# Half-step FFN, stick-breaking attention, second half-step FFN and final norm

A Trainium2 kernel in raw Bass, and a series of changes to it. Each change is traced through the code, then its result is given.

The kernel keeps the hidden state `h` on chip and takes it through `norm` and `ffn`, `norm` and eight attention heads, `norm` and `ffn` again, and a last row scaling. Each operand of `product` is split into a float32r high half and a low half, and three of their cross products are added in PSUM. The sync engine loads weights, the scalar engine makes high halves and activations, GpSimd and the vector engine make low halves, and the tensor engine multiplies. The buffers of the phases share columns of one `scratch` and one `work` tensor. Only semaphore counts such as `lo`, `grouped`, `evacuated` and `a_split` order the engines, and inside loops most of their thresholds are computed from the loop index.

## The inputs

The reference program's inputs, by name, type and shape:

~~~text
x: float32 [1, 1024, 1024]
meta_tokens: float32 [16, 1024]
ffn1_norm: float32 [1, 1024]
ffn1_w_in: float32 [1, 1024, 5632]
ffn1_w_out: float32 [1, 2816, 1024]
mix_norm: float32 [1, 1024]
ffn2_norm: float32 [1, 1024]
ffn2_w_in: float32 [1, 1024, 5632]
ffn2_w_out: float32 [1, 2816, 1024]
sb_w_qkv: float32 [1, 1024, 3072]
sb_w_o: float32 [1, 1024, 1024]
diff_w_qkv: float32 [0, 1024, 3072]
diff_lambda: float32 [0, 4, 128]
diff_subln: float32 [0, 256]
diff_w_o: float32 [0, 1024, 1024]
swa_w_qkv: float32 [0, 1024, 1280]
swa_sinks: float32 [0, 16]
swa_w_o: float32 [0, 1024, 1024]
final_norm: float32 [1024]
~~~

## The kernel

This version passes the check below. Parts that the changes do not touch are left out, as marked.

~~~python
from contextlib import ExitStack
import concourse.bass as bass
from concourse import mybir
F32 = mybir.dt.float32
F32R = mybir.dt.float32r
ALU = mybir.AluOpType
ACT = mybir.ActivationFunctionType
P = 128
BANK = 512
FRAMES, META, D_MODEL = 1024, 16, 1024
TOKENS = FRAMES + META
KT = D_MODEL // P
D_FF = 2816
FF_PAIRS = D_FF // (2 * P)
HEADS = 8
EPS = 1e-5
Q_SCALE = float(P) ** -0.5
NEG = -1e30
ALL_CHUNKS = [(0, 348), (348, 348), (696, 344)]
FRAME_CHUNKS = [(0, BANK), (BANK, BANK)]
META_TILE = FRAMES // P
def attention_steps():
    steps = []
    for chunk in (1, 0):
        q_begin, q_end = chunk * BANK, (chunk + 1) * BANK
        for tile in range(q_end // P - 1, -1, -1):
            first = min(max(tile * P, q_begin), q_end - 2 * P)
            mask = None if tile * P < q_begin else P - (tile * P - first)
            steps.append((chunk, tile, first, q_end - first, mask))
        steps.append((chunk, META_TILE, q_begin, BANK, None))
    return steps
STEPS = attention_steps()
S = len(STEPS)
COMPLETIONS = sum(tile != META_TILE for _, tile, _, _, _ in STEPS)
LAST_OF_CHUNK = {chunk: max(t for t in range(S) if STEPS[t][0] == chunk) for chunk in (0, 1)}
SLOTS = S + 3
G_V, G_Q1, G_K, G_VT, G_Q0, G_O = 0, 3, 4, 7, 10, 11
GROUPS_FIRST, GROUPS = 11, 27
VT_GROUPS = [(0, 4), (4, 8), (8, 9)]
Q0_SLOTS = 4
def o_groups(slot, place):
    if slot < Q0_SLOTS:
        return []
    if slot < Q0_SLOTS + 4:
        return [2 * (slot - Q0_SLOTS) + place]
    return [8 + slot - 8] if place == 1 and slot < 16 else []
def group_base(h):
    return 0 if isinstance(h, int) and h == 0 else GROUPS * h - (GROUPS - GROUPS_FIRST)
def completions_before(t):
    return sum(STEPS[s][1] != META_TILE for s in range(t))
def wait(engine, semaphore, value):
    if isinstance(value, int) and value <= 0:
        return
    engine.wait_ge(semaphore, value)
def build(nc, x, meta, gains_in, w1_in, w1_out, w2_in, w2_out, w_qkv, w_o, g_final, out):
    ctx = ExitStack()
    with ctx:
        def sbuf(name, shape, dtype):
            return ctx.enter_context(nc.sbuf_tensor(name, shape, dtype))
        def sem(name):
            return ctx.enter_context(nc.semaphore(name))
# ... lines 62 to 75 left out
        psum = ctx.enter_context(nc.psum_tensor("psum", [P, 8, BANK], F32))
        def piece(arena, at, *dims):
            size = 1
            for n in dims:
                size *= n
            flat = arena[:, at:at + size]
            if len(dims) == 2:
                return flat.rearrange("p (a b) -> p a b", a=dims[0])
            if len(dims) == 3:
                return flat.rearrange("p (a b c) -> p a b c", a=dims[0], b=dims[1])
            return flat
        x_tiles = piece(scratch, 4096, 4, D_MODEL)
        sq = piece(scratch, 4096, 3, BANK)
        rstd = piece(scratch, 5632, 2, BANK)
        un = piece(scratch, 6656, 3, BANK)
        stage_g = piece(scratch, 0, KT, 2 * P)
        stage_u = piece(scratch, 2048, KT, 2 * P)
        stage_d = piece(scratch, 4096, 2, D_MODEL)
        silu_g = piece(scratch, 6144, 2, BANK)
        hidden = piece(scratch, 7168, 2, BANK)
        stage_a = piece(scratch, 0, 2, D_MODEL)
        zs = piece(scratch, 2048, 4, BANK)
        sp = piece(scratch, 4096, 3, BANK)
        wf = piece(scratch, 5632, 2, BANK)
        v_t = piece(scratch, 6656, TOKENS)
        out_tiles = piece(scratch, 0, 4, D_MODEL)
        gain_row = piece(scratch, 4096, D_MODEL)
        square_out = piece(scratch, 6144, 2, BANK)
        wg = piece(work, 0, 2, KT, 2 * P)
        wu = piece(work, 4096, 2, KT, 2 * P)
        wd = piece(work, 8192, 2, 2, D_MODEL)
        hid_hi = piece(work, 12288, 2, TOKENS)
        hid_lo = piece(work, 14368, 2, TOKENS)
        wq = piece(work, 0, 2, KT, P)
        w_kv = piece(work, 2048, 2, KT, P)
        wo = piece(work, 4096, 2, D_MODEL)
        q = piece(work, 6144, 2, FRAMES)
        k = piece(work, 8192, 2, TOKENS)
# ... lines 114 to 127 left out
        ffns = [{name: sem(f"ffn{n}_{name}") for name in
                 ("g_loaded", "u_loaded", "d_loaded", "g_hi", "u_hi", "d_hi", "g_split", "u_split",
                  "d_split", "gate", "up", "silu", "hidden", "hid_hi", "hid_lo", "down", "added")}
                for n in range(2)]
        a_loaded = [sem(f"a_loaded{i}") for i in range(2)]
# ... lines 133 to 162 left out
        CONSTANTS = 8
        NORM_BANK = 3
        def attention_over(engine):
            engine.wait_ge(evacuated, GROUPS_FIRST + GROUPS * (HEADS - 1) + 16)
        def ffn_over(engine, n):
            chunks = len(ALL_CHUNKS) if n == 0 else len(FRAME_CHUNKS)
            engine.wait_ge(ffns[n]["added"], FF_PAIRS * chunks * KT)
        def norm_over(engine, n):
            engine.wait_ge(norms[n]["lo"], KT * (len(FRAME_CHUNKS) if n == 2 else len(ALL_CHUNKS)))
        block = ctx.enter_context(nc.Block())
        @block.sync
        def _(sp_eng):
            def load_x(t):
                rows = META if t == META_TILE else P
                src = meta[:, :] if t == META_TILE else x[t * P:(t + 1) * P, :]
                if t >= 4:
                    sp_eng.wait_ge(x_transposed, t - 3)
                sp_eng.dma_start(x_tiles[0:rows, t % 4, :], src).then_inc(x_loaded[t % 4], 16)
            def ffn_sources(n, i):
                w_in, w_out = (w1_in, w1_out) if n == 0 else (w2_in, w2_out)
                gate = w_in[:, bass.ds(i * (2 * P), 2 * P)].rearrange("(k p) f -> p k f", p=P)
                up = w_in[:, bass.ds((i + FF_PAIRS) * (2 * P), 2 * P)].rearrange("(k p) f -> p k f", p=P)
                down = w_out[bass.ds(i * (2 * P), 2 * P), :].rearrange("(t p) d -> p t d", p=P)
                return gate, up, down
            def ffn_rest(n):
                s = ffns[n]
                with sp_eng.Fori(1, FF_PAIRS) as i:
                    gate, up, down = ffn_sources(n, i)
                    sp_eng.wait_ge(s["g_split"], i)
                    sp_eng.dma_start(stage_g, gate).then_inc(s["g_loaded"], 16)
                    sp_eng.wait_ge(s["u_split"], i)
                    sp_eng.dma_start(stage_u, up).then_inc(s["u_loaded"], 16)
                    sp_eng.wait_ge(s["d_split"], i)
                    sp_eng.dma_start(stage_d, down).then_inc(s["d_loaded"], 16)
            for t in range(4):
                load_x(t)
            gate, up, down = ffn_sources(0, 0)
            sp_eng.dma_start(stage_g, gate).then_inc(ffns[0]["g_loaded"], 16)
            for t in range(4, 9):
                load_x(t)
            sp_eng.dma_start(stage_u, up).then_inc(ffns[0]["u_loaded"], 16)
            sp_eng.dma_start(gains[:], gains_in[:, :, :]).then_inc(gains_loaded, 16)
            sp_eng.wait_ge(norms[0]["lo"], len(ALL_CHUNKS) * KT)
            sp_eng.dma_start(stage_d, down).then_inc(ffns[0]["d_loaded"], 16)
            ffn_rest(0)
            def load_a(unit, kind, head):
                slot = unit[0] % 2
                if kind == 3:
                    src = w_o[bass.ds(head * P, P), :]
                else:
                    src = w_qkv[:, bass.ds((head + kind * HEADS) * P, P)].rearrange("(k p) f -> p k f", p=P)
                dst = stage_a[:, slot, :]
                if kind != 3:
                    dst = dst.rearrange("p (k f) -> p k f", k=KT)
                wait(sp_eng, a_split, unit[0] - 1 + 4 * unit[1])
                sp_eng.dma_start(dst, src).then_inc(a_loaded[slot], 16)
            sp_eng.wait_ge(ffns[0]["g_split"], FF_PAIRS)
            load_a((0, 0), 2, 0)
            load_a((1, 0), 0, 0)
            load_a((2, 0), 1, 0)
            with sp_eng.Fori(0, HEADS - 1) as hd:
                load_a((3, hd), 2, hd + 1)
                load_a((4, hd), 0, hd + 1)
                load_a((5, hd), 3, hd)
                load_a((6, hd), 1, hd + 1)
            load_a((3, HEADS - 1), 3, HEADS - 1)
            attention_over(sp_eng)
            gate, up, down = ffn_sources(1, 0)
            sp_eng.dma_start(stage_g, gate).then_inc(ffns[1]["g_loaded"], 16)
            sp_eng.dma_start(stage_u, up).then_inc(ffns[1]["u_loaded"], 16)
            sp_eng.wait_ge(norms[2]["lo"], len(FRAME_CHUNKS) * KT)
            sp_eng.dma_start(stage_d, down).then_inc(ffns[1]["d_loaded"], 16)
            ffn_rest(1)
            sp_eng.wait_ge(ffns[1]["d_split"], FF_PAIRS)
            sp_eng.dma_start(gain_row, g_final.rearrange("(a n) -> a n", a=1).to_broadcast([P, D_MODEL]))\
                .then_inc(gain_loaded, 16)
            for t in range(FRAMES // P):
                sp_eng.wait_ge(out_scaled, 2 * (t + 1))
                sp_eng.dma_start(out[t * P:(t + 1) * P, :], out_tiles[:, t % 4, :]).then_inc(out_stored[t % 4], 16)
            for slot in range(4):
                sp_eng.wait_ge(out_stored[slot], 16 * (FRAMES // P // 4))
        @block.gpsimd
        def _(pool):
# ... lines 246 to 259 left out
            def ffn(n):
                s = ffns[n]
                def split_gate_up(turn):
                    pool.wait_ge(s["g_hi"], turn + 1)
                    nc.gpsimd.tensor_tensor(wg[:, 1], stage_g, wg[:, 0].bitcast(F32), ALU.subtract)\
                        .then_inc(s["g_split"], 1)
                    pool.wait_ge(s["u_hi"], turn + 1)
                    nc.gpsimd.tensor_tensor(wu[:, 1], stage_u, wu[:, 0].bitcast(F32), ALU.subtract)\
                        .then_inc(s["u_split"], 1)
                def split_down(turn):
                    pool.wait_ge(s["d_hi"], turn + 1)
                    nc.gpsimd.tensor_tensor(wd[:, 1], stage_d, wd[:, 0].bitcast(F32), ALU.subtract)\
                        .then_inc(s["d_split"], 1)
                split_gate_up(0)
                with pool.Fori(0, FF_PAIRS - 1) as i:
                    split_down(i)
                    split_gate_up(i + 1)
                split_down(FF_PAIRS - 1)
            ffn(0)
            def split_weights(unit, kind):
                dst = (wq, w_kv, w_kv, wo)[kind]
                src = stage_a[:, unit[0] % 2, :]
                if kind != 3:
                    src = src.rearrange("p (k f) -> p k f", k=KT)
                pool.wait_ge(a_hi, unit[0] + 1 + 4 * unit[1])
                nc.gpsimd.tensor_tensor(dst[:, 1], src, dst[:, 0].bitcast(F32), ALU.subtract)\
                    .then_inc(a_split, 1)
            def head(hd, last):
                for s in range(SLOTS):
                    if s < S:
                        n, rows = STEPS[s][3], META if STEPS[s][1] == META_TILE else P
                        pool.wait_ge(sp_hi_done, S * hd + s + 1)
                        nc.gpsimd.tensor_tensor(sp_lo[0:rows, s % 2, 0:n], sp[0:rows, s % 3, 0:n],
                                                sp_hi[0:rows, s % 2, 0:n].bitcast(F32), ALU.subtract)\
                            .then_inc(sp_lo_done, 1)
                    if 2 <= s < S + 2:
                        t = s - 2
                        n, rows = STEPS[t][3], META if STEPS[t][1] == META_TILE else P
                        pool.wait_ge(w_hi_done, S * hd + t + 1)
                        nc.gpsimd.tensor_tensor(w_lo[0:rows, t % 2, 0:n], wf[0:rows, t % 2, 0:n],
                                                w_hi[0:rows, t % 2, 0:n].bitcast(F32), ALU.subtract)\
                            .then_inc(w_lo_done, 1)
                    if s == 5 and not last:
                        split_weights((3, hd), 2)
                    if s == 7 and not last:
                        split_weights((4, hd), 0)
                if last:
                    split_weights((3, hd), 3)
                else:
                    split_weights((5, hd), 3)
                    split_weights((6, hd), 1)
            split_weights((0, 0), 2)
            split_weights((1, 0), 0)
            split_weights((2, 0), 1)
            with pool.Fori(0, HEADS - 1) as hd:
                head(hd, last=False)
            head(HEADS - 1, last=True)
            ffn(1)
        @block.scalar
        def _(act):
            for t in range(9):
                cols = META if t == META_TILE else P
                act.wait_ge(x_transposed, t + 1)
                b = (2 * t + 1) % 8
                src = psum[:, b, :].rearrange("p (k c) -> p k c", k=4)[:, :, 0:cols]
                nc.scalar.activation(h[:, 4:8, t * P:t * P + cols], src, ACT.Copy).then_inc(h_high, 1)
            def norm(n, chunks, meanwhile):
                s = norms[n]
                def square(c, kt):
                    m, (at, cols) = c * KT + kt, chunks[c]
                    wait(act, s["summed"], m - 2)
                    nc.scalar.activation(sq[:, m % 3, 0:cols], h[:, kt, at:at + cols], ACT.Square)\
                        .then_inc(s["squared"], 1)
                def root(c):
                    cols = chunks[c][1]
                    act.wait_ge(s["summed"], KT * (c + 1))
                    if c >= 2:
                        act.wait_ge(s["un"], KT * (c - 1))
                    nc.scalar.activation(rstd[:, c % 2, 0:cols], psum[:, NORM_BANK + c, 0:cols], ACT.Sqrt,
                                         scale=1.0 / D_MODEL, bias=eps[:, 0:1]).then_inc(s["root"], 1)
                def hi(c, kt):
                    m, (at, cols) = c * KT + kt, chunks[c]
                    act.wait_ge(s["un"], m + 1)
                    nc.scalar.activation(u_hi[:, kt, at:at + cols], un[:, m % 3, 0:cols], ACT.Copy)\
                        .then_inc(s["hi"], 1)
                for c in (0, 1):
                    for kt in range(KT):
                        square(c, kt)
                meanwhile()
                root(0)
                for kt in range(KT):
                    if len(chunks) > 2:
                        square(2, kt)
                    hi(0, kt)
                for c in range(1, len(chunks)):
                    root(c)
                    for kt in range(KT):
                        hi(c, kt)
                norm_over(act, n)
            def split_gate_up(n, turn):
                s = ffns[n]
                act.wait_ge(s["g_loaded"], 16 * turn + 16)
                nc.scalar.activation(wg[:, 0], stage_g, ACT.Copy).then_inc(s["g_hi"], 1)
                act.wait_ge(s["u_loaded"], 16 * turn + 16)
                nc.scalar.activation(wu[:, 0], stage_u, ACT.Copy).then_inc(s["u_hi"], 1)
            def ffn(n, chunks):
                s = ffns[n]
                per_turn = 2 * len(chunks)
                def turn(i, last):
                    for c, (at, cols) in enumerate(chunks):
                        for ft in range(2):
                            m = 2 * c + ft
                            act.wait_ge(s["gate"], per_turn * i + m + 1)
                            nc.scalar.activation(silu_g[:, m % 2, 0:cols], psum[:, 2 * (m % 2), 0:cols], ACT.Silu)\
                                .then_inc(s["silu"], 1)
                            act.wait_ge(s["hidden"], per_turn * i + m + 1)
                            nc.scalar.activation(hid_hi[:, ft, at:at + cols], hidden[:, m % 2, 0:cols], ACT.Copy)\
                                .then_inc(s["hid_hi"], 1)
                            if m == 0:
                                act.wait_ge(s["d_loaded"], 16 * i + 16)
                                nc.scalar.activation(wd[:, 0], stage_d, ACT.Copy).then_inc(s["d_hi"], 1)
                    if not last:
                        split_gate_up(n, i + 1)
                with act.Fori(0, FF_PAIRS - 1) as i:
                    turn(i, last=False)
                turn(FF_PAIRS - 1, last=True)
            act.wait_ge(h_low, 9)
            act.wait_ge(h_high, 9)
            act.wait_ge(eps_set, 1)
            norm(0, ALL_CHUNKS, lambda: split_gate_up(0, 0))
            ffn(0, ALL_CHUNKS)
            def split_weights(unit, kind):
                dst = (wq, w_kv, w_kv, wo)[kind]
                index = unit[0] + 4 * unit[1]
                src = stage_a[:, unit[0] % 2, :]
                if kind != 3:
                    src = src.rearrange("p (k f) -> p k f", k=KT)
                act.wait_ge(a_loaded[unit[0] % 2], 16 * (unit[0] // 2 + 1) + 32 * unit[1])
                nc.scalar.activation(dst[:, 0], src, ACT.Copy).then_inc(a_hi, 1)
            def head(hd, first, last):
                base = group_base(hd)
                def group_ready(g):
                    act.wait_ge(grouped, base + g + 1)
                group_ready(G_V + 2)
                split_weights((2, 0) if first else (6, hd - 1), 1)
                group_ready(G_Q1)
                nc.scalar.activation(q[:, 0, BANK:], psum[:, 6 + G_Q1 % 2, :], ACT.Copy, scale=Q_SCALE)\
                    .then_inc(proj_hi, 1)
                for c, (at, cols) in enumerate(ALL_CHUNKS):
                    group_ready(G_K + c)
                    nc.scalar.activation(k[:, 0, at:at + cols], psum[:, 6 + (G_K + c) % 2, 0:cols], ACT.Copy)\
                        .then_inc(proj_hi, 1)
                for c, (t0, t1) in enumerate(VT_GROUPS):
                    rows = META if t0 == META_TILE else P
                    group_ready(G_VT + c)
                    src = psum[0:rows, 6 + (G_VT + c) % 2, 0:(t1 - t0) * P].rearrange("p (t d) -> p t d", d=P)
                    nc.scalar.activation(v[0:rows, 0, t0:t1, :], src, ACT.Copy).then_inc(proj_hi, 1)
                for s in range(SLOTS):
                    if s < S:
                        _, tile, _, n, _ = STEPS[s]
                        rows = META if tile == META_TILE else P
                        z, z_sb, e = psum[0:rows, s % 2, 0:n], zs[0:rows, s % 4, 0:n], sp[0:rows, s % 3, 0:n]
                        act.wait_ge(scored, S * hd + s + 1)
                        wait(act, w_done, S * hd + (s - 3 if s >= 4 else 0))
                        nc.scalar.activation(z_sb, z, ACT.Copy).then_inc(z_read, 1)
                        wait(act, sp_lo_done, S * hd + (s - 2 if s >= 3 else 0))
                        nc.scalar.activation(e, z, ACT.Abs).then_inc(z_read, 1)
                        act.wait_ge(z_read, 2 * (S * hd + s + 1))
                        nc.scalar.activation(e, e, ACT.Exp, scale=-1.0).then_inc(exped, 1)
                        act.wait_ge(exped, S * hd + s + 1)
                        nc.scalar.activation(e, e, ACT.Ln, bias=1.0).then_inc(logged, 1)
                    if 2 <= s < S + 2:
                        t = s - 2
                        n, rows = STEPS[t][3], META if STEPS[t][1] == META_TILE else P
                        act.wait_ge(logw_done, S * hd + t + 1)
                        wait(act, w_lo_done, S * hd + (t - 1 if t >= 2 else 0))
                        nc.scalar.activation(wf[0:rows, t % 2, 0:n], zs[0:rows, t % 4, 0:n], ACT.Exp)\
                            .then_inc(w_done, 1)
                    if s == Q0_SLOTS - 1:
                        group_ready(G_Q0)
                        nc.scalar.activation(q[:, 0, 0:BANK], psum[:, 6 + G_Q0 % 2, :], ACT.Copy, scale=Q_SCALE)\
                            .then_inc(proj_hi, 1)
                    if s == 5 and not last:
                        split_weights((3, hd), 2)
                    if s == 7 and not last:
                        split_weights((4, hd), 0)
                    for chunk, slot in ((1, LAST_OF_CHUNK[1] + 4), (0, SLOTS - 1)):
                        if s == slot:
                            act.wait_ge(weighed, S * hd + LAST_OF_CHUNK[chunk] + 1)
                            nc.scalar.activation(o[:, 0, chunk * BANK:(chunk + 1) * BANK], psum[:, 4 + chunk, :],
                                                 ACT.Copy).then_inc(o_hi_done, 1)
                if not first:
                    group_ready(GROUPS - 1)
                split_weights((3, hd) if last else (5, hd), 3)
            def split_first_weights():
                split_weights((0, 0), 2)
                split_weights((1, 0), 0)
            ffn_over(act, 0)
            norm(1, ALL_CHUNKS, split_first_weights)
            head(0, first=True, last=False)
            with act.Fori(1, HEADS - 1) as hd:
                head(hd, first=False, last=False)
            head(HEADS - 1, first=False, last=True)
            attention_over(act)
            norm(2, FRAME_CHUNKS, lambda: split_gate_up(1, 0))
            ffn(1, FRAME_CHUNKS)
            ffn_over(act, 1)
            for t in range(FRAMES // P):
                for half in range(2):
                    m = 2 * t + half
                    act.wait_ge(out_transposed, m + 1)
                    wait(act, out_squared, m - 1)
                    nc.scalar.activation(square_out[:, m % 2, :], psum[:, m % 8, :], ACT.Square,
                                         accum_out=stats[:, t, half:half + 1]).then_inc(out_squared, 1)
                act.wait_ge(out_total, t + 1)
                nc.scalar.activation(stats[:, t, 3:4], stats[:, t, 2:3], ACT.Sqrt, scale=1.0 / D_MODEL,
                                     bias=eps[:, 0:1]).then_inc(out_root, 1)
        @block.vector
        def _(dve):
            nc.vector.memset(eps[:], EPS).then_inc(eps_set, 1)
            for t in range(META_TILE + 1):
                cols = META if t == META_TILE else P
                dve.wait_ge(x_transposed, t + 1)
                src = psum[:, (2 * t) % 8, :].rearrange("p (k c) -> p k c", k=4)[:, :, 0:cols]
                nc.vector.tensor_copy(h[:, 0:4, t * P:t * P + cols], src).then_inc(h_low, 1)
            def norm(n, chunks):
                s = norms[n]
                def lo(c, kt):
                    m, (at, cols) = c * KT + kt, chunks[c]
                    dve.wait_ge(s["hi"], m + 1)
                    nc.vector.tensor_tensor(u_lo[:, kt, at:at + cols], un[:, m % 3, 0:cols],
                                            u_hi[:, kt, at:at + cols].bitcast(F32), ALU.subtract)\
                        .then_inc(s["lo"], 1)
                for c, (at, cols) in enumerate(chunks):
                    dve.wait_ge(s["root"], c + 1)
                    nc.vector.reciprocal(rstd[:, c % 2, 0:cols], rstd[:, c % 2, 0:cols]).then_inc(s["rstd"], 1)
                    dve.wait_ge(s["rstd"], c + 1)
                    for kt in range(KT):
                        m = c * KT + kt
                        wait(dve, s["lo"], m - 2)
                        nc.vector.scalar_tensor_tensor(out=un[:, m % 3, 0:cols], in0=h[:, kt, at:at + cols],
                                                       scalar=gains[:, n, kt:kt + 1], in1=rstd[:, c % 2, 0:cols],
                                                       op0=ALU.mult, op1=ALU.mult).then_inc(s["un"], 1)
                        if kt:
                            lo(c, kt - 1)
                    lo(c, KT - 1)
                norm_over(dve, n)
            def ffn(n, chunks):
                s = ffns[n]
                per_turn, adds = 2 * len(chunks), KT * len(chunks)
                with dve.Fori(0, FF_PAIRS) as i:
                    for c, (at, cols) in enumerate(chunks):
                        for ft in range(2):
                            m = 2 * c + ft
                            dve.wait_ge(s["silu"], per_turn * i + m + 1)
                            dve.wait_ge(s["up"], per_turn * i + m + 1)
                            if m >= 2:
                                dve.wait_ge(s["hid_lo"], per_turn * i + m - 1)
                            nc.vector.tensor_tensor(hidden[:, m % 2, 0:cols], silu_g[:, m % 2, 0:cols],
                                                    psum[:, 2 * (m % 2) + 1, 0:cols], ALU.mult)\
                                .then_inc(s["hidden"], 1)
                            dve.wait_ge(s["hid_hi"], per_turn * i + m + 1)
                            nc.vector.tensor_tensor(hid_lo[:, ft, at:at + cols], hidden[:, m % 2, 0:cols],
                                                    hid_hi[:, ft, at:at + cols].bitcast(F32), ALU.subtract)\
                                .then_inc(s["hid_lo"], 1)
                    for c, (at, cols) in enumerate(chunks):
                        for dt in range(KT):
                            m = c * KT + dt
                            dve.wait_ge(s["down"], adds * i + m + 1)
                            nc.vector.scalar_tensor_tensor(out=h[:, dt, at:at + cols], in0=psum[:, 4 + m % 4, 0:cols],
                                                           scalar=0.5, in1=h[:, dt, at:at + cols],
                                                           op0=ALU.mult, op1=ALU.add).then_inc(s["added"], 1)
            def head(hd, first):
                base = group_base(hd)
                def group_ready(g):
                    dve.wait_ge(grouped, base + g + 1)
                def lo(dst, src, hi, scale=None):
                    if scale is None:
                        done = nc.vector.tensor_tensor(dst, src, hi.bitcast(F32), ALU.subtract)
                    else:
                        done = nc.vector.scalar_tensor_tensor(out=dst, in0=src, scalar=scale, in1=hi.bitcast(F32),
                                                              op0=ALU.mult, op1=ALU.subtract)
                    done.then_inc(evacuated, 1)
# ... lines 543 to 551 left out
                for c, (t0, t1) in enumerate(VT_GROUPS):
                    rows = META if t0 == META_TILE else P
                    dve.wait_ge(proj_hi, 8 * hd + 5 + c)
                    src = psum[0:rows, 6 + (G_VT + c) % 2, 0:(t1 - t0) * P].rearrange("p (t d) -> p t d", d=P)
                    lo(v[0:rows, 1, t0:t1, :], src, v[0:rows, 0, t0:t1, :])
                for s in range(SLOTS):
                    if 2 <= s < S + 2:
# ... lines 559 to 567 left out
                        n, rows = STEPS[s][3], META if STEPS[s][1] == META_TILE else P
                        e = sp[0:rows, s % 3, 0:n]
                        dve.wait_ge(logged, S * hd + s + 1)
                        nc.vector.scalar_tensor_tensor(out=e, in0=zs[0:rows, s % 4, 0:n], scalar=0.0, in1=e,
                                                       op0=ALU.max, op1=ALU.add).then_inc(softplused, 1)
                        dve.wait_ge(softplused, S * hd + s + 1)
                        if s >= 2 and STEPS[s - 2][1] == META_TILE:
                            dve.wait_ge(summed, S * hd + s - 1)
                        elif s >= 2:
                            dve.wait_ge(completed, COMPLETIONS * hd + completions_before(s - 1))
                        nc.vector.tensor_copy(sp_hi[0:rows, s % 2, 0:n], e).then_inc(sp_hi_done, 1)
                    if 2 <= s < S + 2:
                        t = s - 2
                        n, rows = STEPS[t][3], META if STEPS[t][1] == META_TILE else P
                        dve.wait_ge(w_done, S * hd + t + 1)
                        wait(dve, weighed, S * hd + (t - 1 if t >= 2 else 0))
                        nc.vector.tensor_copy(w_hi[0:rows, t % 2, 0:n], wf[0:rows, t % 2, 0:n])\
                            .then_inc(w_hi_done, 1)
                    if s == Q0_SLOTS - 1:
                        dve.wait_ge(proj_hi, 8 * hd + 8)
                        lo(q[:, 1, 0:BANK], psum[:, 6 + G_Q0 % 2, :], q[:, 0, 0:BANK], Q_SCALE)
                    for place in (0, 1):
                        if not first:
                            for g in o_groups(s, place):
                                group_ready(G_O + g)
                                add_output(g)
                    for chunk, slot in ((1, LAST_OF_CHUNK[1] + 4), (0, SLOTS - 1)):
                        if s == slot:
                            cols = slice(chunk * BANK, (chunk + 1) * BANK)
                            dve.wait_ge(o_hi_done, 2 * hd + 2 - chunk)
                            nc.vector.tensor_tensor(o[:, 1, cols], psum[:, 4 + chunk, :], o[:, 0, cols].bitcast(F32),
                                                    ALU.subtract).then_inc(o_lo_done, 1)
            def add_output(g):
                dt, chunk = g % KT, 1 - g // KT
                cols = slice(chunk * BANK, (chunk + 1) * BANK)
                nc.vector.tensor_tensor(h[:, dt, cols], psum[:, 6 + (G_O + g) % 2, :], h[:, dt, cols], ALU.add)\
                    .then_inc(evacuated, 1)
# ... lines 605 to 610 left out
            norm(1, ALL_CHUNKS)
            head(0, first=True)
            with dve.Fori(1, HEADS) as hd:
                head(hd, first=False)
            for g in range(16):
                dve.wait_ge(grouped, group_base(HEADS) + g + 1)
                add_output(g)
            attention_over(dve)
# ... lines 619 to 621 left out
            def scale_rows(t):
                if t >= 4:
                    dve.wait_ge(out_stored[t % 4], 16 * (t // 4))
                dve.wait_ge(out_rstd, t + 1)
                for half in range(2):
                    cols = slice(half * BANK, (half + 1) * BANK)
                    nc.vector.scalar_tensor_tensor(out=out_tiles[:, t % 4, cols], in0=psum[:, (2 * t + half) % 8, :],
                                                   scalar=stats[:, t, 3:4], in1=gain_row[:, cols],
                                                   op0=ALU.mult, op1=ALU.mult).then_inc(out_scaled, 1)
# ... lines 631 to 640 left out
        def _(pe):
            def product(dst, w_halves, x_halves, start, stop):
                (wh, wl), (xh, xl) = w_halves, x_halves
                nc.tensor.matmul(dst, wh, xh, start=start, stop=False, skip_group_check=True)
                nc.tensor.matmul(dst, wh, xl, start=False, stop=False, skip_group_check=True)
                return nc.tensor.matmul(dst, wl, xh, start=False, stop=stop, skip_group_check=True)
# ... lines 647 to 658 left out
            def norm(n, chunks):
                s = norms[n]
                for c, (_, cols) in enumerate(chunks):
                    for kt in range(KT):
                        m = c * KT + kt
                        pe.wait_ge(s["squared"], m + 1)
                        nc.tensor.matmul(psum[:, NORM_BANK + c, 0:cols], ones[:], sq[:, m % 3, 0:cols],
                                         start=kt == 0, stop=kt == KT - 1).then_inc(s["summed"], 1)
            def ffn(n, chunks):
                s = ffns[n]
                per_turn, adds = 2 * len(chunks), KT * len(chunks)
                with pe.Fori(0, FF_PAIRS) as i:
                    for c, (at, cols) in enumerate(chunks):
                        pe.wait_ge(norms[n * 2]["lo"], KT * (c + 1))
                        for ft in range(2):
                            m = 2 * c + ft
                            if m >= 2:
                                pe.wait_ge(s["hidden"], per_turn * i + m - 1)
                            for w, split, done, bank in ((wg, "g_split", "gate", 0), (wu, "u_split", "up", 1)):
                                if m == 0:
                                    pe.wait_ge(s[split], i + 1)
                                f = slice(ft * P, (ft + 1) * P)
                                for kt in range(KT):
                                    last = product(psum[:, 2 * (m % 2) + bank, 0:cols],
                                                   (w[:, 0, kt, f], w[:, 1, kt, f]),
                                                   (u_hi[:, kt, at:at + cols], u_lo[:, kt, at:at + cols]),
                                                   start=kt == 0, stop=kt == KT - 1)
                                last.then_inc(s[done], 1)
                    pe.wait_ge(s["d_split"], i + 1)
                    for c, (at, cols) in enumerate(chunks):
                        pe.wait_ge(s["hid_lo"], per_turn * i + 2 * c + 2)
                        for dt in range(KT):
                            m = c * KT + dt
                            if m >= 4:
                                pe.wait_ge(s["added"], adds * i + m - 3)
                            d = slice(dt * P, (dt + 1) * P)
                            for ft in range(2):
                                last = product(psum[:, 4 + m % 4, 0:cols], (wd[:, 0, ft, d], wd[:, 1, ft, d]),
                                               (hid_hi[:, ft, at:at + cols], hid_lo[:, ft, at:at + cols]),
                                               start=ft == 0, stop=ft == 1)
                            last.then_inc(s["down"], 1)
            def output_group(g):
                dt, chunk = g % KT, 1 - g // KT
                cols, d = slice(chunk * BANK, (chunk + 1) * BANK), slice(dt * P, (dt + 1) * P)
                product(psum[:, 6 + (G_O + g) % 2, :], (wo[:, 0, d], wo[:, 1, d]),
                        (o[:, 0, cols], o[:, 1, cols]), start=True, stop=True).then_inc(grouped, 1)
            def head(hd, first):
                base = group_base(hd)
                def bank_free(g):
                    wait(pe, evacuated, base + (g - 1 if g else 0))
                def project(g, w, at, cols, kts=range(KT)):
                    for kt in kts:
                        last = product(psum[:, 6 + g % 2, 0:cols], (w[:, 0, kt, :], w[:, 1, kt, :]),
                                       (u_hi[:, kt, at:at + cols], u_lo[:, kt, at:at + cols]),
                                       start=kt == 0, stop=kt == KT - 1)
                    if kts[-1] == KT - 1:
                        last.then_inc(grouped, 1)
                units = 4 * hd
                pe.wait_ge(a_split, units if not first else 1)
                for c, (at, cols) in enumerate(ALL_CHUNKS):
                    pe.wait_ge(norms[1]["lo"], KT * (c + 1))
                    bank_free(G_V + c)
                    project(G_V + c, w_kv, at, cols)
                bank_free(G_Q1)
                pe.wait_ge(a_split, units + 1 if not first else 2)
                project(G_Q1, wq, BANK, BANK)
                pe.wait_ge(a_split, units + 3)
# ... lines 726 to 737 left out
                def score(t):
# ... lines 739 to 748 left out
                    last = product(dst, (k[:, 0, keys], k[:, 1, keys]), (q[:, 0, at:at + n], q[:, 1, at:at + n]),
                                   start=True, stop=mask_at is None)
                    if mask_at is not None:
                        last = nc.tensor.matmul(psum[:, t % 2, 0:2 * P], ident_r[:], mask[:, mask_at:mask_at + 2 * P],
                                                start=False, stop=True, skip_group_check=True)
                    last.then_inc(scored, 1)
                def running_sum(t, triangle, start, stop):
                    chunk, tile, at, n, _ = STEPS[t]
                    rows = META if tile == META_TILE else P
                    at -= chunk * BANK
                    dst = psum[:, 2 + chunk, at:at + n]
                    nc.tensor.matmul(dst, triangle[0:rows, :], sp_hi[0:rows, t % 2, 0:n],
                                     start=start, stop=False, skip_group_check=True)
                    return nc.tensor.matmul(dst, triangle[0:rows, :], sp_lo[0:rows, t % 2, 0:n],
                                            start=False, stop=stop, skip_group_check=True)
# ... lines 764 to 809 left out
            with pe.Fori(1, HEADS) as hd:
                head(hd, first=False)
            pe.wait_ge(a_split, 4 * HEADS)
            pe.wait_ge(o_lo_done, 2 * HEADS)
            for g in range(16):
                wait(pe, evacuated, group_base(HEADS) + (g - 1 if g else 0))
                output_group(g)
            norm(2, FRAME_CHUNKS)
# ... lines 818 to 827 left out
def kernel(**inputs):
# ... lines 829 to 841 left out
    args = [nc.dram_tensor(name, a.shape, mybir.dt.from_np(a.dtype), kind="ExternalInput").ap()
            for name, a in arrays.items()]
    out = nc.dram_tensor("out_dram", (FRAMES, D_MODEL), F32, kind="ExternalOutput").ap()
# ... lines 845 to 848 left out
~~~

## The check

Each version is built for the chip and then run in the instruction-level simulator with its race detector on. The run must end, and the outputs must be finite and agree with the reference within bounds. A version can fail by a data race (a PSUM bank conflict among them), a semaphore race, a deadlock, NaN or inf, wrong values, a read of memory that it has not written, or a refusal by the build. The simulator fills memory that was never written with NaN and refuses most reads of bytes that still belong to an earlier tile.

## Change 1, to the kernel above

~~~diff
--- before.py
+++ after.py
@@ -207,10 +207,13 @@
             ffn_rest(0)
             def load_a(unit, kind, head):
                 slot = unit[0] % 2
+                first = head * P if kind == 3 else head * P + kind * D_MODEL
+                if not isinstance(first, int):
+                    first = sp_eng.snap(first)
                 if kind == 3:
-                    src = w_o[bass.ds(head * P, P), :]
+                    src = w_o[bass.ds(first, P), :]
                 else:
-                    src = w_qkv[:, bass.ds((head + kind * HEADS) * P, P)].rearrange("(k p) f -> p k f", p=P)
+                    src = w_qkv[:, bass.ds(first, P)].rearrange("(k p) f -> p k f", p=P)
                 dst = stage_a[:, slot, :]
                 if kind != 3:
                     dst = dst.rearrange("p (k f) -> p k f", k=KT)
~~~

The change computes the start offset in `load_a` once as `first`, snaps it when it depends on the loop index, and uses it in both slices. Two things are to be checked: whether `head * P + kind * D_MODEL` selects the same columns of `w_qkv` as before, and whether the sync engine's registers can hold the four snapped offsets of a turn until their transfers are issued.

`HEADS * P` is 8 * 128 = 1024, which is `D_MODEL`. The old start `(head + kind * HEADS) * P` is therefore head * 128 + kind * 1024, the value of `first`. Head 7 of kind 2 starts at 2944 in both forms, and its slice ends at 3072. For kind 3 the start stays `head * P`, on rows of `w_o`. All columns and rows are the same.

Outside the loop `head` is an integer, as in `load_a((0, 0), 2, 0)`, and nothing is snapped. Inside `sp_eng.Fori(0, HEADS - 1)` the four calls make four snapped values beside `hd`. Each is used by one slice, and its last use is the `dma_start` that ends its own call; the next call makes its own. At that point the call needs `hd`, its `first` and the threshold of its `a_split` wait, so little is live even if the earlier three are kept. `hd` moves on only after the fourth `dma_start` in the sync stream, and a snapped value is a copy that no later call rewrites. Each transfer is issued with its own offset.

Verdict: it passes the check.

Result: the version passed the check.

## Change 2, to the kernel above

This one passes the check and is taken as given; a later change starts from it.

~~~diff
--- before.py
+++ after.py
@@ -180,9 +180,12 @@
                 sp_eng.dma_start(x_tiles[0:rows, t % 4, :], src).then_inc(x_loaded[t % 4], 16)
             def ffn_sources(n, i):
                 w_in, w_out = (w1_in, w1_out) if n == 0 else (w2_in, w2_out)
-                gate = w_in[:, bass.ds(i * (2 * P), 2 * P)].rearrange("(k p) f -> p k f", p=P)
-                up = w_in[:, bass.ds((i + FF_PAIRS) * (2 * P), 2 * P)].rearrange("(k p) f -> p k f", p=P)
-                down = w_out[bass.ds(i * (2 * P), 2 * P), :].rearrange("(t p) d -> p t d", p=P)
+                first, up_first = i * (2 * P), i * (2 * P) + D_FF
+                if not isinstance(i, int):
+                    first, up_first = sp_eng.snap(first), sp_eng.snap(up_first)
+                gate = w_in[:, bass.ds(first, 2 * P)].rearrange("(k p) f -> p k f", p=P)
+                up = w_in[:, bass.ds(up_first, 2 * P)].rearrange("(k p) f -> p k f", p=P)
+                down = w_out[bass.ds(first, 2 * P), :].rearrange("(t p) d -> p t d", p=P)
                 return gate, up, down
             def ffn_rest(n):
                 s = ffns[n]
~~~

## Change 3, to the kernel above

~~~diff
--- before.py
+++ after.py
@@ -456,6 +456,7 @@
                 split_weights((1, 0), 0)
             ffn_over(act, 0)
             norm(1, ALL_CHUNKS, split_first_weights)
+            nc.scalar.preload_act_table_set("natural_log_exp_and_others")
             head(0, first=True, last=False)
             with act.Fori(1, HEADS - 1) as hd:
                 head(hd, first=False, last=False)
~~~

The change adds a call that loads the activation table set `natural_log_exp_and_others` on the scalar engine between the second `norm` and the first `head`. Two things are to be checked: whether that set holds every function `head` uses, namely `Copy`, `Abs`, `Exp` and `Ln`, and whether the later `Sqrt`, `Square` and `Silu` activations still run with a set that holds them.

`head` issues four functions on the scalar engine: `ACT.Copy` for `q`, `k`, `v`, `zs`, `o` and the weights, `ACT.Abs`, `ACT.Exp` and `ACT.Ln`. The Trainium skill's page "ScalarE: Activation LUTs" places exp and ln together in `natural_log_exp_and_others` and says that copy and abs stand in every set, so all four are found there. The call follows `norm(1, ALL_CHUNKS, split_first_weights)`, which ends in `norm_over(act, n)` with `lo` at 24. `lo` 23 waited for `hi` at 24, the last activation of that `norm`, so no activation is at work when the tables change.

Later come `ACT.Square` and `ACT.Sqrt` in `norm(2, ...)`, `ACT.Silu` in the second `ffn`, and Square and Sqrt in the tail. The same page states that a pass of the compiler back end puts a load before every activation that needs one, so these get their own sets. The call names only a set and has no `then_inc`, so no count moves: `proj_hi` still gains 1 + 3 + 3 + 1 = 8 per head.

Verdict: it passes the check.

Result: the version passed the check.

## Change 4, on top of change 2

~~~diff
--- before.py
+++ after.py
@@ -210,10 +210,13 @@
             ffn_rest(0)
             def load_a(unit, kind, head):
                 slot = unit[0] % 2
+                first = head * P if kind == 3 else head * P + kind * D_MODEL
+                if not isinstance(first, int):
+                    first = sp_eng.snap(first)
                 if kind == 3:
-                    src = w_o[bass.ds(head * P, P), :]
+                    src = w_o[bass.ds(first, P), :]
                 else:
-                    src = w_qkv[:, bass.ds((head + kind * HEADS) * P, P)].rearrange("(k p) f -> p k f", p=P)
+                    src = w_qkv[:, bass.ds(first, P)].rearrange("(k p) f -> p k f", p=P)
                 dst = stage_a[:, slot, :]
                 if kind != 3:
                     dst = dst.rearrange("p (k f) -> p k f", k=KT)
@@ -358,7 +361,6 @@
                     root(c)
                     for kt in range(KT):
                         hi(c, kt)
-                norm_over(act, n)
             def split_gate_up(n, turn):
                 s = ffns[n]
                 act.wait_ge(s["g_loaded"], 16 * turn + 16)
@@ -438,7 +440,7 @@
                         wait(act, w_lo_done, S * hd + (t - 1 if t >= 2 else 0))
                         nc.scalar.activation(wf[0:rows, t % 2, 0:n], zs[0:rows, t % 4, 0:n], ACT.Exp)\
                             .then_inc(w_done, 1)
-                    if s == Q0_SLOTS - 1:
+                    if s == Q0_SLOTS:
                         group_ready(G_Q0)
                         nc.scalar.activation(q[:, 0, 0:BANK], psum[:, 6 + G_Q0 % 2, :], ACT.Copy, scale=Q_SCALE)\
                             .then_inc(proj_hi, 1)
@@ -506,7 +508,6 @@
                         if kt:
                             lo(c, kt - 1)
                     lo(c, KT - 1)
-                norm_over(dve, n)
             def ffn(n, chunks):
                 s = ffns[n]
                 per_turn, adds = 2 * len(chunks), KT * len(chunks)
@@ -586,7 +587,7 @@
                         wait(dve, weighed, S * hd + (t - 1 if t >= 2 else 0))
                         nc.vector.tensor_copy(w_hi[0:rows, t % 2, 0:n], wf[0:rows, t % 2, 0:n])\
                             .then_inc(w_hi_done, 1)
-                    if s == Q0_SLOTS - 1:
+                    if s == Q0_SLOTS:
                         dve.wait_ge(proj_hi, 8 * hd + 8)
                         lo(q[:, 1, 0:BANK], psum[:, 6 + G_Q0 % 2, :], q[:, 0, 0:BANK], Q_SCALE)
                     for place in (0, 1):
~~~

The change snaps the offset in `load_a`, drops `norm_over` from the scalar and vector `norm`, and moves both engines' `G_Q0` evacuation to slot `Q0_SLOTS`. Two things are to be checked: whether every read of `un` by `lo` is ordered before `silu_g`, `hidden` or `v_t` overwrites those bytes, and whether the waits on `proj_hi`, `grouped` and `evacuated` around `G_Q0` remain satisfiable in order.

In the first `norm`, `lo` at m = 22 reads `un` slot 1, columns 7168 to 7511 of `scratch`; `hidden` slot 0 starts at column 7168 too. The vector queue holds `un` 23, `lo` 22, `lo` 23, then the first write of `hidden`. That write waits for `silu` and `up` at 1. Silu follows `hi` 23 on the scalar engine, so it shows `un` at 24, that is, work up to `un` 23. `up` comes from chunk 0, for which the tensor engine waited for `lo` at 8 and for `g_split` and `u_split` at 1. None of these asks for the 23rd `lo`, so the multiply into `hidden` races with that read.

`silu_g` slot 1 meets `un` slot 0, but `lo` 21 stands before `un` 23 and is covered. `v_t` after the second `norm` is left open in the same way and comes later. VectorE's queue is strict FIFO, but the detector still wants a semaphore here.

Both `G_Q0` steps move to slot 4 together: in head 0 `proj_hi` still reaches 8, and in the vector queue group 10 stands before `o_groups(4, 0)`; whether the waits of the later heads can all be met is not traced here. The first `norm` runs before all of that.

Verdict: it fails with a data race.

Result: the version failed with a data race.

~~~text
RaceCondition: Single-core race (core 0)
WRITE(scratch) without proper synchronization with prior op READ(scratch) which is DVE instruction #60, but this WRITE is only synchronized with DVE instructions through #59.
Prior Instruction I-1758 : DVE TensorTensor wait:S[norm0_hi]>=23 out=[dt.float32r@u_lo_set+6936:[[8320, 128], [1, 344]]] in=[dt.float32@scratch_set+7168:[[8192, 128], [1, 344]], dt.float32@u_hi_set+6936:[[8320, 128], [1, 344]]] op=AluOpType.subtract  update:S[norm0_lo]++1
Current Instruction I-1772 : DVE TensorTensor wait:S[ffn0_up]>=R[DVE_tmp_1768] out=[dt.float32@scratch_set+7168:[[8192, 128], [1, 348]]] in=[dt.float32@scratch_set+6144:[[8192, 128], [1, 348]], dt.float32@psum_set+512:[[4096, 128], [1, 348]]] op=AluOpType.mult  update:S[ffn0_hidden]++1
~~~
